# A change to a kernel

A Trainium2 kernel in Tile for eight cores. Each change is traced through the code before it is run; then its result is given, and at the end why.

## The inputs

From the reference program:

~~~python
D_MODEL = 1024
BATCH = 1
SEQ = 512
DEPTH = 2
GRID_W = 64
CTX_LEN = 256
N_MIXERS = 3
EPS = 1e-6
POOL_WINDOWS = (2, 4, 8, 16)
POOL_GROUPS = 4
POOL_GW = D_MODEL // POOL_GROUPS
HEAD_DIM = 128
N_HEADS = D_MODEL // HEAD_DIM
N_KV_HEADS = N_HEADS // 2
QKV_WIDTH = (N_HEADS + 2 * N_KV_HEADS) * HEAD_DIM
ROPE_BASE = 10000.0
Q_BLOCK = 128
CHUNK = 128
GMLP_HALF = 2 * D_MODEL
GMLP_GROUPS = 8
GMLP_GW = GMLP_HALF // GMLP_GROUPS
D_FF = 4 * D_MODEL
kernel_name = "hybrid_pool_gqa_gmlp_dit_block"
_drawn_inputs = setup_float32
def setup_float32(seed: int = 0) -> dict:
    key = jax.random.key(0)
    ks = jax.random.split(key, 24)
    f32 = jnp.float32
    D = D_MODEL
    nP, nA, nG = n_layers_of(0), n_layers_of(1), n_layers_of(2)
    def nrm(k, shape, s):
        return jax.random.normal(k, shape, f32) * s
    return {
        "x": nrm(ks[0], (BATCH, SEQ, D), 1.0),
        "c": nrm(ks[1], (BATCH, D), 1.0),
        "ctx": nrm(ks[2], (BATCH, CTX_LEN, D), 1.0),
        "c_ctx": nrm(ks[3], (D,), 1.0),
        "ada_w": nrm(ks[4], (DEPTH, D, 6 * D), 0.5 * D ** -0.5),
        "ada_b": nrm(ks[5], (DEPTH, 6 * D), 0.02),
        "norm_g": 1.0 + nrm(ks[6], (DEPTH, 2, D), 0.02),
        "mlp_w1": nrm(ks[7], (DEPTH, D, D_FF), D ** -0.5),
        "mlp_w2": nrm(ks[8], (DEPTH, D_FF, D), D_FF ** -0.5),
        "pool_w": nrm(ks[9], (nP, POOL_GROUPS, POOL_GW, POOL_GW), POOL_GW ** -0.5),
        "pool_scale": 1.0 + nrm(ks[10], (nP, D), 0.02),
        "attn_w_qkv": nrm(ks[11], (nA, D, QKV_WIDTH), D ** -0.5),
        "attn_w_o": nrm(ks[12], (nA, N_HEADS * HEAD_DIM, D), (N_HEADS * HEAD_DIM) ** -0.5),
        "attn_q_g": 1.0 + nrm(ks[13], (nA, HEAD_DIM), 0.02),
        "attn_k_g": 1.0 + nrm(ks[14], (nA, HEAD_DIM), 0.02),
        "gm_w_in": nrm(ks[15], (nG, D, 2 * GMLP_HALF), D ** -0.5),
        "gm_ln_g": 1.0 + nrm(ks[16], (nG, GMLP_HALF), 0.02),
        "gm_ln_b": nrm(ks[17], (nG, GMLP_HALF), 0.02),
        "gm_ws": nrm(ks[18], (nG, GMLP_GROUPS, CHUNK, CHUNK), CHUNK ** -0.5),
        "gm_bs": nrm(ks[19], (nG, GMLP_GROUPS, CHUNK), 0.02),
        "gm_w_out": nrm(ks[20], (nG, GMLP_HALF, D), GMLP_HALF ** -0.5),
        "final_g": 1.0 + nrm(ks[21], (D,), 0.02),
    }
def setup_float32(seed=0):
    import zlib
    import numpy as np
    out = dict(_drawn_inputs(seed))
    spreads = {}
    factors = {'ctx': 5.938,
     'norm_g': 4.136,
     'pool_scale': 8.0,
     'attn_q_g': 26.809,
     'attn_k_g': 28.134,
     'final_g': 7.471}
    for name, (base, spread) in spreads.items():
        noise = np.random.default_rng([zlib.crc32(name.encode()), seed]).standard_normal(out[name].shape)
        drawn = base * np.exp(spread * noise) if base else spread * noise
        out[name] = __import__('jax').numpy.asarray(drawn.astype(out[name].dtype))
    for name, factor in factors.items():
        out[name] = (out[name] * factor).astype(out[name].dtype)
    return out
def setup_inputs():
    return {k: jnp.asarray(v).astype(jnp.bfloat16) for k, v in setup_float32(0).items()}
~~~

## The kernel

This version passes the check below. Parts that the changes do not touch are left out, as marked.

~~~python
import numpy as np
import concourse.bass as bass
from concourse import mybir
from concourse.expressions import smax, smin
from concourse.masks import make_identity
F32 = mybir.dt.float32
BF16 = mybir.dt.bfloat16
F16 = mybir.dt.float16
ALU = mybir.AluOpType
# ... lines 10 to 16 stand in the diff
    return {
        "ada_w": (None, None, X),
        "ada_b": (None, X),
        "mlp_w1": (None, None, X),
        "mlp_w2": (None, X, None),
        "attn_w_o": (None, X, None),
    }
def pool_table():
    tab = np.zeros((8, 128, 5, 96), np.float32)
    for core in range(8):
        for length, own, halo, row0, col0 in ((512, 64, 80, 0, 0), (256, 32, 48, 80, 64)):
            start = min(max(own * core - 8, 0), length - halo)
            for i in range(own):
                pos = own * core + i
                for g, win in enumerate(WINDOWS):
                    lo, hi = max(pos - win // 2, 0), min(pos + win - win // 2, length)
                    tab[core, row0 + lo - start : row0 + hi - start, g, col0 + i] = 1.0 / (hi - lo)
                    tab[core, row0 + pos - start, g, col0 + i] -= 1.0
                tab[core, row0 + pos - start, 4, col0 + i] = 1.0
# ... lines 36 to 42 left out
    rot = np.zeros((128, 128))
    for base in (0, 64):
        for i in range(32):
            rot[base + 32 + i, base + i] = -1.0
            rot[base + i, base + 32 + i] = 1.0
    return np.concatenate([cos, sin, rot], 1).astype(np.float16)
def kernel(tc, ins, outs):
    nc = tc.nc
    out = outs[0]
    ptab_d = nc.inline_tensor(pool_table(), name="pool_table")
    rtab_d = nc.inline_tensor(rope_table(), name="rope_table")
    with (
        tc.sbuf_pool(name="const", bufs=1) as cp,
        tc.sbuf_pool(name="work", bufs=1) as wp,
        tc.sbuf_pool(name="rot", bufs=2) as rp,
        tc.psum_pool(name="ps", bufs=4) as pp,
        tc.psum_pool(name="ps2", bufs=2) as pp2,
    ):
        VAR = (0, 0, 1)
        def psum(name):
# ... lines 63 to 80 stand in the diff
        wqkv = const([128, 8, 3, 128], BF16, "wqkv")
        wo = const([128, 1024], BF16, "wo")
        rtab = const([128, 1152], F16, "rtab")
        poolw = const([128, 4, 2, 256], BF16, "poolw")
        idb = const([128, 128], BF16, "idb")
        idh = const([128, 128], F16, "idh")
        ones = const([128, 128], BF16, "ones")
# ... lines 88 to 94 stand in the diff
            nc.scalar.activation(dst, src, ACT.Ln, bias=epst[:])
            nc.scalar.activation(dst, dst, ACT.Exp, scale=-0.5)
        with (
            tc.collective(replica_groups=[list(range(8))], shared_outs=shared, sems=SEMS) as cc,
            tc.manual_schedule(),
        ):
            sems = list(cc.sems)
            def bcast(dst, src, **kw):
                sem = sems.pop(0)
                inc = cc.remote_dma_broadcast_einops(dst, src, remote_sem=sem, **kw)
                return lambda full: cc.wait_inc(sem, inc, acquire=[full])
            def gather(dst, src):
                bcast(dst[:].rearrange("p r k t -> p r (k t)"), src[:].rearrange("p k t -> p (k t)"),
                      repeat="R p f -> S p R f")(dst[:])
            def scatter(dst, src):
                bcast(dst[:], src[:].rearrange("p s d t -> p s (d t)"), rearrange="R p S f -> S p R f")(dst[:])
            def gate(t):
                nc.gpsimd.memset(t, 0.0)
            vecsrc = lambda ap: ap.rearrange("(a b) -> a b", b=128)
            adasrc = [ins["ada_w"][l, :, :].rearrange("(k p) n -> p k n", p=128) for l in range(2)]
            nc.sync.dma_start(out=S1[0:8, :], in_=vecsrc(ins["c"][0, :]))
            nc.scalar.dma_start(out=S1[8:16, :], in_=vecsrc(ins["c_ctx"][:]))
# ... lines 117 to 123 stand in the diff
            nc.vector.memset(ones_h[:], 1.0 / 128)
            make_identity(nc, idb[:])
            nc.vector.tensor_copy(idh[:], idb[:])
            pid = nc.gpsimd.partition_id()
            s_lat = smin(smax(pid * 64 - 8, 0), 432)
            s_ctx = smin(smax(pid * 32 - 8, 0), 208)
            nc.gpsimd.dma_start(out=xt[0:80, :], in_=ins["x"][0, bass.ds(s_lat, 80), :])
# ... lines 131 to 136 stand in the diff
            nc.vector.tensor_copy(cv[:], pc[:])
            ex = wp.tile([128, 16], F32, name="ex")
            nc.scalar.activation(ex[:], cv[:], ACT.Exp, scale=-1.0)
            nc.scalar.dma_start(out=S2[12:44, :], in_=ins["norm_g"][:, :, :].rearrange("l i (a b) -> (l i a) b", b=128))
            nc.scalar.dma_start(out=S2[44:52, :], in_=vecsrc(ins["pool_scale"][0, :]))
            nc.vector.tensor_scalar(ex[:], ex[:], 1.0, None, ALU.add)
            nc.vector.reciprocal(ex[:], ex[:])
            sil = wp.tile([128, 16], F32, name="sil")
            nc.vector.tensor_tensor(sil[:], cv[:], ex[:], ALU.mult)
            s4 = const([128, 8, 4], BF16, "s4")
            silv = sil[:].rearrange("p (v k) -> p k v", v=2)
            nc.vector.tensor_copy(s4[:, :, 0:2], silv)
            nc.vector.tensor_tensor(s4[:, :, 2:4], silv, s4[:, :, 0:2], ALU.subtract)
            def ada_mm(l, ps, pieces):
                for q in pieces:
                    for j in range(6):
                        for k in (2 * q, 2 * q + 1):
                            nc.tensor.matmul(
                                ps[:, 24 * q + 4 * j : 24 * q + 4 * j + 4],
                                adaw[l][:, k, 128 * j : 128 * j + 128], s4[:, k, :],
                                start=k == 2 * q, stop=k == 2 * q + 1,
                            )
            def ada_out(l, ps):
                tmp = wp.tile([128, 6, 2], F32, name=f"mt{l}")
                nc.vector.tensor_reduce(
                    tmp[:], ps[:, 0:96].rearrange("p (q j h v) -> p j v q h", q=4, j=6, h=2), AX.XY, ALU.add
                )
                md = const([128, 6, 2], F32, f"md{l}")
                nc.vector.tensor_tensor(
                    md[:], tmp[:], vec[:, 6 * l : 6 * l + 6].unsqueeze(2).broadcast_to((128, 6, 2)), ALU.add
                )
                bcast(
                    mods[l][:].rearrange("p (r j) v -> p r (j v)", r=8), md[:].rearrange("p j v -> p (j v)"),
                    repeat="R p f -> S p R f",
                )(mods[l][:])
            pa0 = psum("pa0")
            ada_mm(0, pa0, (0, 1, 2))
            scr = wp.tile([128, 1024], BF16, name="scr")
            ssx = wp.tile([128, 1], F32, name="ssx")
# ... lines 176 to 189 stand in the diff
                    pxT[:, k // 4, 96 * (k % 4) : 96 * (k % 4) + 96],
                    xt[:, 128 * k : 128 * k + 128], ptab[:, 4, :], start=True, stop=True,
                )
            xT = const([128, 8, 96], F32, "xT")
            xn = wp.tile([128, 1024], F16, name="xn")
            nc.vector.tensor_scalar(xn[:], xt[:], rx[:], None, ALU.mult)
            nc.scalar.activation(
# ... lines 197 to 204 stand in the diff
            gate(w1[0][0:1, 0, 0:1])
            gate(adaw[1][0:1, 0, 0:1])
            nc.sync.dma_start(out=w1[0][:], in_=ins["mlp_w1"][0, :, :].rearrange("(k p) n -> p k n", p=128))
            nc.sync.dma_start(out=adaw[1][:, 0:4, :], in_=adasrc[1][:, 0:4, :])
            ppT = psum2("ppT")
            for k in range(8):
                nc.tensor.matmul(
                    ppT[:, k // 4, 96 * (k % 4) : 96 * (k % 4) + 96],
                    xn[:, 128 * k : 128 * k + 128], ptab[:, k // 2, :], start=True, stop=True,
                )
            def chunk(l, q):
# ... lines 216 to 257 stand in the diff
            ppv = ppT[:, :, 0:384].rearrange("p a (b t) -> p a b t", t=96)
            pT = [None] * 3
            py = [None] * 3
            def pool_scale(s):
                pT[s] = wp.tile([128, 8, 32], F16, name=f"pT{s}")
                vmul(
                    pT[s][:].rearrange("p (a b) t -> p a b t", a=2), ppv[:, :, :, 32 * s : 32 * s + 32],
                    A0[:, :, VAR[s] : VAR[s] + 1].rearrange("p (a b) t -> p a b t", a=2).broadcast_to((128, 2, 4, 32)),
                )
            def pool_mm(s):
                py[s] = psum(f"py{s}")
                for dt in range(8):
                    for k in range(2):
                        nc.tensor.matmul(
                            py[s][:, 32 * dt : 32 * dt + 32],
                            poolw[:, dt // 2, k, 128 * (dt % 2) : 128 * (dt % 2) + 128],
                            pT[s][:, 2 * (dt // 2) + k, :], start=k == 0, stop=k == 1,
                        )
            pool_scale(0)
            pool_mm(0)
            pool_scale(1)
# ... lines 279 to 285 stand in the diff
            pool_mm(2)
            c0[1].residual(py[1])
            c0[0].finish()
            gate(w2[0][0:1, 0, 0:1])
            gate(adaw[1][0:1, 4, 0:1])
            nc.sync.dma_start(out=w2[0][:], in_=ins["mlp_w2"][0, :, :].rearrange("(k p) n -> p k n", p=128))
            nc.sync.dma_start(out=adaw[1][:, 4:8, :], in_=adasrc[1][:, 4:8, :])
            c0[1].stat()
            c0[2].residual(py[2])
            c0[1].finish()
            c0[2].stat()
            c0[2].finish()
            kv = pid // 2
            wsrc = ins["attn_w_qkv"][0, :, :].rearrange("(k p) n -> p k n", p=128)
            nc.gpsimd.dma_start(out=wqkv[:, :, 0, :], in_=wsrc[:, :, bass.ds(pid * 128, 128)])
            nc.gpsimd.dma_start(out=wqkv[:, :, 1, :], in_=wsrc[:, :, bass.ds(kv * 128 + 1024, 128)])
# ... lines 302 to 315 stand in the diff
                    nc.scalar.activation(r[:], ps[:, 0:256], ACT.Relu)
                    vmul(z[:, f], r[:], r[:])
                    hooks.get(("f", f), lambda: None)()
                part = rp.tile([128, 8, 8, 32], BF16, name="part", tag="part")
                for dt in range(8):
# ... lines 321 to 332 stand in the diff
                    nc.vector.tensor_copy(dst, src)
                else:
                    nc.scalar.activation(dst, src, ACT.Copy)
            pa1 = psum2("pa1")
            pa1v = pa1[:, 0, :]
            ada_mm(1, pa1v, (0, 1))
            c1 = [None] * 3
            AB = {}
            def ada1_tail():
                ada_mm(1, pa1v, (2, 3))
                ada_out(1, pa1v)
            def ada1_scales():
# ... lines 345 to 353 stand in the diff
                    rm = const([128, 128], F16, f"rm{i}")
                    nc.vector.tensor_scalar(rm[:], rtab[:, 1024:1152], gs[:], None, ALU.mult)
                    cm = const([128, 512], F16, f"cm{i}")
                    nc.vector.tensor_scalar(cm[:], rtab[:, 0:512], gs[:], None, ALU.mult)
                    rotm.append(rm)
                    cosm.append(cm)
# ... lines 360 to 376 stand in the diff
            w1.append(const([128, 8, 512], BF16, "w1_1", "wa"))
            w2.append(const([128, 4, 1024], BF16, "w2_1", "wb"))
            nc.sync.dma_start(out=w1[1][:], in_=ins["mlp_w1"][1, :, :].rearrange("(k p) n -> p k n", p=128))
            nc.sync.dma_start(out=w2[1][:], in_=ins["mlp_w2"][1, :, :].rearrange("(k p) n -> p k n", p=128))
# ... lines 381 to 394 stand in the diff
                return sq
            def head_stat(sq):
                ss = psum("hs")
                nc.tensor.matmul(ss[:, 0:256], ones_h[:], sq[:], start=True, stop=True)
                rs = rp.tile([128, 256], F32, name="hrs", tag="hrs")
                rsqrt_eps(rs[:], ss[:, 0:256])
                return rs
            def normed(ps, rs):
                xh = rp.tile([128, 256], F16, name="xh", tag="xh")
                vmul(xh[:], ps[:, 0:256], rs[:])
                return xh
            def rope(i, s, xh, dst):
                pr = psum("pr")
                nc.tensor.matmul(pr[:, 0:256], rotm[i][:], xh[:], start=True, stop=True)
                t1 = rp.tile([128, 256], F32, name="t1", tag="t1")
# ... lines 410 to 416 stand in the diff
                return vT
            def v_trans(s, vT):
                pt = pp.tile([128, 2, 128], BF16, name="ptv", tag="one")
# ... lines 420 to 451 stand in the diff
                    nc.tensor.matmul(
                        sc[:, i, 0:384], qT[t // 2][:, 128 * (t % 2) : 128 * (t % 2) + 128],
                        kT[:, 384 * i : 384 * i + 384], start=True, stop=True,
                    )
                return sc
            def softmax(sc):
                scv = sc[:, :, 0:384]
                nm = rp.tile([128, 1], F32, name="nm")
                nc.vector.tensor_reduce(nm[:], scv, AX.XY, ALU.max, negate=True)
                p = rp.tile([128, 768], F16, name="p")
                sm = rp.tile([128, 1], F32, name="sm")
                nc.scalar.activation(
                    p[:].rearrange("p (a b) -> p a b", a=2), scv, ACT.Exp, bias=nm[:], accum_out=sm[:]
                )
                return p, sm
            def diag(sm):
                rsm = rp.tile([128, 1], F32, name="rsm")
                nc.vector.reciprocal(rsm[:], sm[:])
                D = rp.tile([128, 128], F16, name="D")
                nc.vector.tensor_scalar(D[:], idh[:], rsm[:], None, ALU.mult)
                return D
            def trans(p, D):
                pTs = rp.tile([128, 6, 128], BF16, name="pTs")
                for half in range(2):
                    pt = psum("ptr")
                    for i in range(3):
                        kk = 3 * half + i
                        nc.tensor.matmul(
                            pt[:, 128 * i : 128 * i + 128], p[:, 128 * kk : 128 * kk + 128], D[:],
                            start=True, stop=True,
                        )
                    dst = pTs[:, 3 * half : 3 * half + 3].rearrange("p a b -> p (a b)")
                    if half:
                        nc.vector.tensor_copy(dst, pt[:, 0:384])
# ... lines 486 to 573 stand in the diff
~~~

## The check

Each version is built for the chip and then run in the instruction-level simulator with its race detector on. The run must end, and the outputs must be finite and agree with the reference within bounds. A version can fail by a data race, a semaphore race, a deadlock, NaN or inf, wrong values, a read of memory that it has not written, or a refusal by the build. The simulator fills memory that was never written with NaN and refuses most reads of bytes that still belong to an earlier tile. Tile gives a tile its slot at its first write; tiles of one tag take their slots in the order in which the code first writes them, while other ready work may be reordered; a deadlock over slots is found when the kernel is built.

## Change 1, to the kernel above

~~~diff
--- before.py
+++ after.py
@@ -10,7 +10,7 @@
 ACT = mybir.ActivationFunctionType
 AX = mybir.AxisListType
 EPS = 1e-6
-SEMS = 19
+SEMS = 27
 WINDOWS = (2, 4, 8, 16)
 def input_shard_spec():
     X = ("core_a", "core_b", "hbm")
@@ -63,18 +63,20 @@
             return pp.tile([128, 512], F32, name=name, tag="one")
         def psum2(name):
             return pp2.tile([128, 2, 512], F32, name=name, tag="two")
-        def kt(ps):
-            return ps[:, 0:256].rearrange("p (k t) -> p k t", k=8)
+        def kt(ps, n):
+            return ps[:, 0 : 8 * n].rearrange("p (k t) -> p k t", k=8)
         def const(shape, dt, name, tag=None):
             return cp.tile(shape, dt, name=name, **({"tag": tag} if tag else {}))
         mods = [const([128, 48, 2], F32, f"mods{l}") for l in range(2)]
-        m_all = [[const([128, 8, 8, 32], F16, f"m{i}_all{s}") for s in range(n)] for i, n in ((0, 3), (1, 2))]
+        m_all = [const([128, 8, 8, 32], F16, f"m0_all{s}") for s in range(3)]
+        m1_all = [const([128, 8, 8, 16], F16, f"m1_all{t}") for t in range(4)]
         a_all = [const([128, 8, 8, 32], F16, f"a_all{s}") for s in range(3)]
-        rcv = [[const([128, 8, 256], BF16, f"rcv{l}{s}") for s in range(n)] for l, n in ((0, 3), (1, 2))]
-        rcvo = [const([128, 8, 256], BF16, f"rcvo{s}") for s in range(2)]
-        fin = const([64, 8, 1024], BF16, "fin")
-        finv = [fin[0:32], fin[32:64]]
-        shared = [t[:] for t in (*mods, *m_all[0], *m_all[1], *a_all, *rcv[0], *rcv[1], *rcvo)] + finv
+        rcv = [const([128, 8, 256], BF16, f"rcv{s}") for s in range(3)]
+        rcvo = [const([128, 8, 128], BF16, f"rcvo{t}") for t in range(4)]
+        rcv1 = [const([128, 8, 128], BF16, f"rcv1{t}") for t in range(4)]
+        fin = const([112, 8, 1024], BF16, "fin")
+        finv = [fin[32 * t : 32 * t + 16] for t in range(4)]
+        shared = [t[:] for t in (*mods, *m_all, *m1_all, *a_all, *rcv, *rcvo, *rcv1)] + finv
         adaw = [const([128, 8, 768], BF16, f"adaw{l}") for l in range(2)]
         w1 = [const([128, 8, 512], BF16, "w1_0", "wa")]
         w2 = [const([128, 4, 1024], BF16, "w2_0", "wb")]
@@ -88,7 +90,8 @@
         ones_h = const([128, 128], BF16, "ones_h")
         epst = const([128, 1], F32, "epst")
         S1 = const([16, 128], BF16, "S1")
-        S2 = const([62, 128], BF16, "S2")
+        S2 = const([52, 128], BF16, "S2")
+        S3 = const([10, 128], BF16, "S3")
         xt = const([128, 1024], BF16, "xt")
         ptab = const([128, 5, 96], F16, "ptab")
         def rsqrt_eps(dst, src):
@@ -117,7 +120,6 @@
             nc.scalar.preload_act_table_set("natural_log_exp_and_others")
             for kk in range(3):
                 nc.sync.dma_start(out=adaw[0][:, 2 * kk : 2 * kk + 2, :], in_=adasrc[0][:, 2 * kk : 2 * kk + 2, :])
-            nc.sync.dma_start(out=poolw[:], in_=ins["pool_w"][0, :, :, :].rearrange("g (k p) d -> p g k d", p=128))
             nc.scalar.dma_start(out=S2[0:12, :], in_=ins["ada_b"][:, :].rearrange("l (a b) -> (l a) b", b=128))
             nc.vector.memset(epst[:], EPS)
             nc.vector.memset(ones[:], 1.0 / 1024)
@@ -131,6 +133,7 @@
             nc.gpsimd.dma_start(out=xt[80:128, :], in_=ins["ctx"][0, bass.ds(s_ctx, 48), :])
             nc.gpsimd.dma_start(out=ptab[:].rearrange("p a b -> p (a b)"), in_=ptab_d[bass.ds(pid * 128, 128), :])
             nc.gpsimd.dma_start(out=adaw[0][:, 6:8, :], in_=adasrc[0][:, 6:8, :])
+            nc.gpsimd.dma_start(out=poolw[:], in_=ins["pool_w"][0, :, :, :].rearrange("g (k p) d -> p g k d", p=128))
             pc = pp.tile([128, 16], BF16, name="pc", tag="one")
             nc.tensor.transpose(pc[:], S1[:], idb[0:16, 0:16])
             cv = const([128, 16], F32, "cv")
@@ -176,14 +179,11 @@
             nc.scalar.activation(scr[:], xt[:], ACT.Square, scale=1.0 / 32, accum_out=ssx[:])
             rx = wp.tile([128, 1], F32, name="rx")
             rsqrt_eps(rx[:], ssx[:])
-            nc.scalar.dma_start(out=S2[52:53, :], in_=ins["attn_q_g"][:, :])
-            nc.scalar.dma_start(out=S2[53:54, :], in_=ins["attn_k_g"][:, :])
-            nc.scalar.dma_start(out=S2[54:62, :], in_=vecsrc(ins["final_g"][:]))
-            vec = const([128, 62], F32, "vec")
+            vec = const([128, 52], F32, "vec")
             normg = lambda l, i: vec[:, 12 + 16 * l + 8 * i : 20 + 16 * l + 8 * i]
             psc = vec[:, 44:52]
-            qg, kg = vec[:, 52:53], vec[:, 53:54]
-            fg = vec[:, 54:62]
+            vec3 = const([128, 10], F32, "vec3")
+            qg, kg, fg = vec3[:, 0:1], vec3[:, 1:2], vec3[:, 2:10]
             pxT = psum2("pxT")
             for k in range(8):
                 nc.tensor.matmul(
@@ -197,8 +197,8 @@
                 xT[:].rearrange("p (a b) t -> p a b t", a=2),
                 pxT[:, :, 0:384].rearrange("p a (b t) -> p a b t", t=96), ACT.Copy,
             )
-            pv = pp.tile([128, 62], BF16, name="pv", tag="one")
-            nc.tensor.transpose(pv[:], S2[:], idb[0:62, 0:62])
+            pv = pp.tile([128, 52], BF16, name="pv", tag="one")
+            nc.tensor.transpose(pv[:], S2[:], idb[0:52, 0:52])
             nc.vector.tensor_copy(vec[:], pv[:])
             ada_mm(0, pa0, (3,))
             ada_out(0, pa0)
@@ -216,42 +216,46 @@
                 return mods[l][:, 8 * q : 8 * q + 8, :]
             def gscale(l, i, q, name):
                 t = const([128, 8, 2], F32, name)
-                nc.vector.tensor_scalar(t[:], chunk(l, q), 1.0, None, ALU.add)
-                nc.vector.tensor_tensor(t[:], t[:], normg(l, i).unsqueeze(2).broadcast_to((128, 8, 2)), ALU.mult)
+                nc.vector.scalar_tensor_tensor(
+                    t[:], chunk(l, q), 1.0, normg(l, i).unsqueeze(2).broadcast_to((128, 8, 2)), ALU.add, ALU.mult
+                )
                 return t
-            def ch(sc, s):
-                return sc[:, :, VAR[s] : VAR[s] + 1].broadcast_to((128, 8, 32))
+            def ch(sc, var, n):
+                return sc[:, :, var : var + 1].broadcast_to((128, 8, n))
             def vmul(dst, a, b):
                 nc.vector.tensor_tensor(dst, a, b, ALU.mult)
             def vadd(dst, a, b):
                 nc.vector.tensor_tensor(dst, a, b, ALU.add)
             class Chain:
-                def __init__(self, s, name, G, h_prev, A, B, dst):
-                    self.s, self.name, self.G, self.h_prev, self.A, self.B, self.dst = s, name, G, h_prev, A, B, dst
-                    self.h = const([128, 8, 32], F32, f"h{name}")
+                def __init__(self, n, var, name, G, h_prev, A, B, dst):
+                    self.n, self.var, self.name, self.G, self.h_prev = n, var, name, G, h_prev
+                    self.A, self.B, self.dst = A, B, dst
+                    self.h = const([128, 8, n], F32, f"h{name}")
                 def residual(self, ps):
-                    vmul(self.h[:], kt(ps), ch(self.G, self.s))
+                    n = self.n
+                    vmul(self.h[:], kt(ps, n), ch(self.G, self.var, n))
                     vadd(self.h[:], self.h[:], self.h_prev)
-                    self.sq = rp.tile([128, 8, 32], BF16, name="sq", tag="sq")
+                    self.sq = rp.tile([128, 8, n], BF16, name="sq", tag=f"sq{n}")
                     nc.scalar.activation(self.sq[:], self.h[:], ACT.Square)
-                    self.u = rp.tile([128, 8, 32], F32, name="u", tag="u")
-                    vmul(self.u[:], self.h[:], ch(self.A, self.s))
+                    self.u = rp.tile([128, 8, n], F32, name="u", tag=f"u{n}")
+                    vmul(self.u[:], self.h[:], ch(self.A, self.var, n))
                 def stat(self):
+                    n = self.n
                     ps = psum(f"ss{self.name}")
                     for k in range(8):
-                        nc.tensor.matmul(ps[:, 0:32], ones[:], self.sq[:, k, :], start=k == 0, stop=k == 7)
-                    self.rs = rp.tile([128, 32], F32, name="rs", tag="rs")
-                    rsqrt_eps(self.rs[:], ps[:, 0:32])
+                        nc.tensor.matmul(ps[:, 0:n], ones[:], self.sq[:, k, :], start=k == 0, stop=k == 7)
+                    self.rs = rp.tile([128, n], F32, name="rs", tag=f"rs{n}")
+                    rsqrt_eps(self.rs[:], ps[:, 0:n])
                 def finish(self):
-                    rb = self.rs[:].unsqueeze(1).broadcast_to((128, 8, 32))
-                    m = rp.tile([128, 8, 32], F16, name="m", tag="m")
-                    vmul(self.u[:], self.u[:], rb)
-                    vadd(m[:], self.u[:], ch(self.B, self.s))
+                    n = self.n
+                    m = rp.tile([128, 8, n], F16, name="m", tag=f"m{n}")
+                    vmul(self.u[:], self.u[:], self.rs[:].unsqueeze(1).broadcast_to((128, 8, n)))
+                    vadd(m[:], self.u[:], ch(self.B, self.var, n))
                     gather(self.dst, m)
-            def reduce_pe(buf, name):
+            def reduce_pe(buf, name, n):
                 ps = psum(f"red{name}")
                 for r in range(8):
-                    nc.tensor.matmul(ps[:, 0:256], idb[:], buf[:, r, :], start=r == 0, stop=r == 7)
+                    nc.tensor.matmul(ps[:, 0 : 8 * n], idb[:], buf[:, r, :], start=r == 0, stop=r == 7)
                 return ps
             A0 = gscale(0, 0, 1, "A0")
             Gp = const([128, 8, 2], F32, "Gp")
@@ -279,7 +283,10 @@
             pool_mm(1)
             vmul(Gp[:], chunk(0, 2), psc.unsqueeze(2).broadcast_to((128, 8, 2)))
             A1 = gscale(0, 1, 4, "A1")
-            c0 = [Chain(s, f"0{s}", Gp, xT[:, :, 32 * s : 32 * s + 32], A1, chunk(0, 3), m_all[0][s]) for s in range(3)]
+            c0 = [
+                Chain(32, VAR[s], f"0{s}", Gp, xT[:, :, 32 * s : 32 * s + 32], A1, chunk(0, 3), m_all[s])
+                for s in range(3)
+            ]
             c0[0].residual(py[0])
             c0[0].stat()
             pool_scale(2)
@@ -302,14 +309,17 @@
             nc.gpsimd.dma_start(out=wqkv[:, :, 2, :], in_=wsrc[:, :, bass.ds(kv * 128 + 1536, 128)])
             gate(rtab[0:1, 0:1])
             nc.sync.dma_start(out=rtab[:], in_=rtab_d[:, :])
-            def mlp(l, s, hooks):
+            nc.sync.dma_start(out=S3[0:1, :], in_=ins["attn_q_g"][:, :])
+            nc.sync.dma_start(out=S3[1:2, :], in_=ins["attn_k_g"][:, :])
+            nc.sync.dma_start(out=S3[2:10, :], in_=vecsrc(ins["final_g"][:]))
+            def mlp0(s, hooks):
                 z = rp.tile([128, 4, 256], BF16, name="z", tag="z")
                 for f in range(4):
                     ps = psum("pz")
                     pvw = ps[:, 0:256].rearrange("p (r t) -> p r t", r=8)
                     for k in range(8):
                         nc.tensor.matmul(
-                            pvw, w1[l][:, k, 128 * f : 128 * f + 128], m_all[l][s][:, :, k, :],
+                            pvw, w1[0][:, k, 128 * f : 128 * f + 128], m_all[s][:, :, k, :],
                             start=k == 0, stop=k == 7,
                         )
                     r = rp.tile([128, 256], F32, name="relu", tag="relu")
@@ -321,12 +331,12 @@
                     ps = psum("po")
                     for f in range(4):
                         nc.tensor.matmul(
-                            ps[:, 0:256], w2[l][:, f, 128 * dt : 128 * dt + 128], z[:, f],
+                            ps[:, 0:256], w2[0][:, f, 128 * dt : 128 * dt + 128], z[:, f],
                             start=f == 0, stop=f == 3,
                         )
                     copy_to(part[:, :, dt, :], ps, dt)
                     hooks.get(("d", dt), lambda: None)()
-                scatter(rcv[l][s], part)
+                scatter(rcv[s], part)
             def copy_to(dst, ps, i):
                 src = ps[:, 0:256].rearrange("p (r t) -> p r t", r=8)
                 if i % 2:
@@ -345,9 +355,15 @@
                 AB[2] = gscale(1, 0, 1, "A2")
                 AB[3] = gscale(1, 1, 4, "A3")
                 for s in range(3):
-                    c1[s] = Chain(s, f"1{s}", chunk(0, 5), c0[s].h[:], AB[2], chunk(1, 0), a_all[s])
+                    c1[s] = Chain(32, VAR[s], f"1{s}", chunk(0, 5), c0[s].h[:], AB[2], chunk(1, 0), a_all[s])
             rotm, cosm = [], []
+            fdiag = const([128, 8, 128], BF16, "fdiag")
             def rope_consts():
+                pg = pp.tile([128, 10], BF16, name="pg", tag="one")
+                nc.tensor.transpose(pg[:], S3[:], idb[0:10, 0:10])
+                nc.vector.tensor_copy(vec3[:], pg[:])
+                for k in range(8):
+                    nc.vector.tensor_scalar(fdiag[:, k, :], idb[:], fg[:, k : k + 1], None, ALU.mult)
                 for i, g in enumerate((qg, kg)):
                     gs = const([128, 1], F32, f"gs{i}")
                     nc.vector.tensor_scalar(gs[:], g, 128.0 ** -0.5 if i == 0 else 1.0, None, ALU.mult)
@@ -360,17 +376,17 @@
             def load1():
                 gate(wo[0:1, 0:1])
                 nc.sync.dma_start(out=wo[:], in_=ins["attn_w_o"][0, :, :])
-            mlp(0, 0, {("f", 3): ada1_tail})
-            mlp(0, 1, {
+            mlp0(0, {("f", 3): ada1_tail})
+            mlp0(1, {
                 ("f", 0): ada1_scales,
-                ("f", 3): lambda: c1[0].residual(reduce_pe(rcv[0][0], "00")),
+                ("f", 3): lambda: c1[0].residual(reduce_pe(rcv[0], "00", 32)),
                 ("d", 1): lambda: c1[0].stat(),
                 ("d", 3): lambda: c1[0].finish(),
             })
             load1()
-            mlp(0, 2, {
-                ("f", 0): rope_consts,
-                ("f", 3): lambda: c1[1].residual(reduce_pe(rcv[0][1], "01")),
+            mlp0(2, {
+                ("f", 2): rope_consts,
+                ("f", 3): lambda: c1[1].residual(reduce_pe(rcv[1], "01", 32)),
                 ("d", 1): lambda: c1[1].stat(),
                 ("d", 3): lambda: c1[1].finish(),
             })
@@ -381,14 +397,12 @@
             qT = [const([128, 256], F16, f"qT{s}") for s in range(2)]
             kT = const([128, 768], F16, "kT")
             V = const([128, 6, 128], BF16, "V")
-            def project(s, c):
-                ps = psum(f"pj{s}{c}")
+            def project(ps, s, c):
                 for k in range(8):
                     nc.tensor.matmul(
                         ps[:, 0:256].rearrange("p (r t) -> p r t", r=8), wqkv[:, k, c, :], a_all[s][:, :, k, :],
                         start=k == 0, stop=k == 7,
                     )
-                return ps
             def square(ps):
                 sq = rp.tile([128, 256], BF16, name="hsq", tag="hsq")
                 nc.scalar.activation(sq[:], ps[:, 0:256], ACT.Square)
@@ -410,7 +424,11 @@
                 vmul(t1[:], xh[:], cosm[i][:, 256 * s : 256 * s + 256])
                 t2 = rp.tile([128, 256], F32, name="t2", tag="t2")
                 vmul(t2[:], pr[:, 0:256], rtab[:, 512 + 256 * s : 768 + 256 * s])
-                vadd(dst, t1[:], t2[:])
+                three = lambda t: t.rearrange("p (r u t) -> p r u t", r=8, u=2)
+                if i:
+                    vadd(dst, t1[:], t2[:])
+                else:
+                    vadd(dst.rearrange("p (u r t) -> p r u t", r=8, u=2), three(t1[:]), three(t2[:]))
             def v_copy(ps):
                 vT = rp.tile([128, 256], BF16, name="vT", tag="vT")
                 nc.scalar.activation(vT[:], ps[:, 0:256], ACT.Copy)
@@ -420,32 +438,50 @@
                 for i in range(2):
                     nc.tensor.transpose(pt[:, i, :], vT[:, 128 * i : 128 * i + 128], idb[:])
                 nc.vector.tensor_copy(V[:, 2 * s : 2 * s + 2, :], pt[:])
-            def qkv_lat(s, mid):
-                pk = project(s, 1)
-                sqk = square(pk)
-                pq = project(s, 0)
-                rk = head_stat(sqk)
-                xk = normed(pk, rk)
-                sqq = square(pq)
-                pvv = project(s, 2)
-                rope(1, s, xk, kT[:, 256 * s : 256 * s + 256])
-                rq = head_stat(sqq)
-                vT = v_copy(pvv)
-                xq = normed(pq, rq)
-                mid()
-                rope(0, s, xq, qT[s][:])
-                v_trans(s, vT)
-            qkv_lat(0, lambda: c1[2].residual(reduce_pe(rcv[0][2], "02")))
+            pj = [psum2(f"pj{s}") for s in range(2)]
+            pk = [pj[s][:, 0, :] for s in range(2)]
+            pq = [pj[s][:, 1, :] for s in range(2)]
+            pvs = [None] * 3
+            def project_v(s):
+                pvs[s] = psum(f"pvs{s}")
+                project(pvs[s], s, 2)
+                return v_copy(pvs[s])
+            kd = lambda s: kT[:, 256 * s : 256 * s + 256]
+            project(pk[0], 0, 1)
+            sqk = square(pk[0])
+            project(pq[0], 0, 0)
+            sqq = square(pq[0])
+            rk = head_stat(sqk)
+            vT0 = project_v(0)
+            xk = normed(pk[0], rk)
+            rq = head_stat(sqq)
+            project(pk[1], 1, 1)
+            sqk = square(pk[1])
+            rope(1, 0, xk, kd(0))
+            xq = normed(pq[0], rq)
+            c1[2].residual(reduce_pe(rcv[2], "02", 32))
+            project(pq[1], 1, 0)
+            sqq = square(pq[1])
+            rk = head_stat(sqk)
+            rope(0, 0, xq, qT[0][:])
             c1[2].stat()
             c1[2].finish()
-            qkv_lat(1, lambda: None)
-            pk = project(2, 1)
-            sqk = square(pk)
-            pvv = project(2, 2)
+            vT1 = project_v(1)
+            xk = normed(pk[1], rk)
+            rq = head_stat(sqq)
+            v_trans(0, vT0)
+            rope(1, 1, xk, kd(1))
+            xq = normed(pq[1], rq)
+            v_trans(1, vT1)
+            rope(0, 1, xq, qT[1][:])
+            pkc = psum("pkc")
+            project(pkc, 2, 1)
+            sqk = square(pkc)
+            vT2 = project_v(2)
             rk = head_stat(sqk)
-            kn = normed(pk, rk)
-            nc.vector.tensor_scalar(kT[:, 512:768], kn[:], kg, None, ALU.mult)
-            v_trans(2, v_copy(pvv))
+            kn = normed(pkc, rk)
+            nc.vector.tensor_scalar(kd(2), kn[:], kg, None, ALU.mult)
+            v_trans(2, vT2)
             def scores(t):
                 sc = psum2("sc")
                 for i in range(2):
@@ -486,88 +522,144 @@
                     else:
                         nc.scalar.activation(dst, pt[:, 0:384], ACT.Copy)
                 return pTs
-            oT = [const([128, 256], BF16, f"oT{s}") for s in range(2)]
             def attend(t, pTs):
                 po = psum("poT")
                 for kk in range(6):
                     nc.tensor.matmul(po[:, 0:128], V[:, kk], pTs[:, kk], start=kk == 0, stop=kk == 5)
-                nc.vector.tensor_copy(oT[t // 2][:, 128 * (t % 2) : 128 * (t % 2) + 128], po[:, 0:128])
-            def out_proj(s):
-                part = rp.tile([128, 8, 8, 32], BF16, name="part", tag="part")
-                for dt in range(8):
+                oT = rp.tile([128, 128], BF16, name="oT", tag="oT")
+                nc.scalar.activation(oT[:], po[:, 0:128], ACT.Copy)
+                return oT
+            def copy_half(part, ps, half):
+                src = ps[:].rearrange("p (d r t) -> p r d t", d=4, r=8)
+                dst = part[:, :, 4 * half : 4 * half + 4, :]
+                if half:
+                    nc.vector.tensor_copy(dst, src)
+                else:
+                    nc.scalar.activation(dst, src, ACT.Copy)
+            def out_proj(t, oT):
+                part = rp.tile([128, 8, 8, 16], BF16, name="parto", tag="parto")
+                for half in range(2):
                     ps = psum("pw")
-                    nc.tensor.matmul(
-                        ps[:, 0:256], wo[:, 128 * dt : 128 * dt + 128], oT[s][:], start=True, stop=True
+                    for i in range(4):
+                        dt = 4 * half + i
+                        nc.tensor.matmul(
+                            ps[:, 128 * i : 128 * i + 128], wo[:, 128 * dt : 128 * dt + 128], oT[:],
+                            start=True, stop=True,
+                        )
+                    copy_half(part, ps, half)
+                scatter(rcvo[t], part)
+            def mlp1(t, hooks):
+                hook = lambda *key: [fn() for fn in hooks.get(key, ())]
+                z = rp.tile([128, 4, 128], BF16, name="z1", tag="z1")
+                for g in range(2):
+                    ps = psum("pz1")
+                    for i in range(2):
+                        f = 2 * g + i
+                        pvw = ps[:, 128 * i : 128 * i + 128].rearrange("p (r t) -> p r t", r=8)
+                        for k in range(8):
+                            nc.tensor.matmul(
+                                pvw, w1[1][:, k, 128 * f : 128 * f + 128], m1_all[t][:, :, k, :],
+                                start=k == 0, stop=k == 7,
+                            )
+                    r = rp.tile([128, 256], F32, name="relu", tag="relu")
+                    nc.scalar.activation(r[:], ps[:, 0:256], ACT.Relu)
+                    vmul(z[:, 2 * g : 2 * g + 2].rearrange("p a b -> p (a b)"), r[:], r[:])
+                    hook("f", g)
+                part = rp.tile([128, 8, 8, 16], BF16, name="parto", tag="parto")
+                for half in range(2):
+                    ps = psum("po1")
+                    for i in range(4):
+                        dt = 4 * half + i
+                        for f in range(4):
+                            nc.tensor.matmul(
+                                ps[:, 128 * i : 128 * i + 128], w2[1][:, f, 128 * dt : 128 * dt + 128], z[:, f],
+                                start=f == 0, stop=f == 3,
+                            )
+                    copy_half(part, ps, half)
+                    hook("d", half)
+                scatter(rcv1[t], part)
+            class Last:
+                def __init__(self, t):
+                    self.t = t
+                def residual(self):
+                    ps = reduce_pe(rcv1[self.t], f"1{self.t}", 16)
+                    hf = rp.tile([128, 8, 16], F32, name="h4", tag="h4")
+                    vmul(hf[:], kt(ps, 16), ch(chunk(1, 5), 0, 16))
+                    self.h = rp.tile([128, 8, 16], BF16, name="h4b", tag="h4b")
+                    vadd(self.h[:], hf[:], c2[self.t].h[:])
+                    self.sq = rp.tile([128, 8, 16], BF16, name="sq", tag="sq16")
+                    nc.scalar.activation(self.sq[:], self.h[:], ACT.Square)
+                def stat(self):
+                    pot = psum2("pot")
+                    for k in range(8):
+                        nc.tensor.matmul(
+                            pot[0:16, k // 4, 128 * (k % 4) : 128 * (k % 4) + 128],
+                            self.h[:, k, :], fdiag[:, k, :], start=True, stop=True,
+                        )
+                    ps = psum("ssf")
+                    for k in range(8):
+                        nc.tensor.matmul(ps[0:16, 0:1], self.sq[:, k, :], ones[:, 0:1], start=k == 0, stop=k == 7)
+                    rs = rp.tile([16, 1], F32, name="rsf", tag="rsf")
+                    nc.scalar.activation(rs[:], ps[0:16, 0:1], ACT.Ln, bias=epst[0:16])
+                    nc.scalar.activation(rs[:], rs[:], ACT.Exp, scale=-0.5)
+                    self.pot, self.rs = pot, rs
+                def store(self):
+                    t = self.t
+                    ot = ots[32 * t : 32 * t + 16]
+                    nc.vector.tensor_scalar(ot[:, 0:512], self.pot[0:16, 0, :], self.rs[:], None, ALU.mult)
+                    nc.scalar.activation(ot[:, 512:1024], self.pot[0:16, 1, :], ACT.Copy, scale=self.rs[:])
+                    bcast(finv[t], ot, repeat="R p f -> S p R f")(finv[t])
+                    nc.sync.dma_start(
+                        out=out[0, :, :].rearrange("(r s p) f -> s p r f", s=4, p=16)[t], in_=finv[t]
                     )
-                    copy_to(part[:, :, dt, :], ps, dt)
-                scatter(rcvo[s], part)
-            c2 = [Chain(s, f"2{s}", chunk(1, 2), c1[s].h[:], AB[3], chunk(1, 3), m_all[1][s]) for s in range(2)]
+            ots = const([112, 1024], BF16, "ots")
+            c2 = [
+                Chain(
+                    16, 0, f"2{t}", chunk(1, 2), c1[t // 2].h[:, :, 16 * (t % 2) : 16 * (t % 2) + 16],
+                    AB[3], chunk(1, 3), m1_all[t],
+                )
+                for t in range(4)
+            ]
+            last = [Last(t) for t in range(4)]
+            red = lambda t: c2[t].residual(reduce_pe(rcvo[t], f"o{t}", 16))
             sc0, sc1 = scores(0), scores(1)
             p0 = softmax(sc0)
+            p1 = softmax(sc1)
             D0 = diag(p0[1])
-            p1 = softmax(sc1)
+            t0 = trans(p0[0], D0)
             sc2 = scores(2)
+            p2 = softmax(sc2)
             D1 = diag(p1[1])
-            t0 = trans(p0[0], D0)
-            p2 = softmax(sc2)
+            o0 = attend(0, t0)
+            t1 = trans(p1[0], D1)
+            out_proj(0, o0)
             sc3 = scores(3)
-            t1 = trans(p1[0], D1)
-            attend(0, t0)
-            attend(1, t1)
-            out_proj(0)
             p3 = softmax(sc3)
             D2 = diag(p2[1])
+            o1 = attend(1, t1)
+            t2 = trans(p2[0], D2)
+            out_proj(1, o1)
+            red(0)
             D3 = diag(p3[1])
-            t2 = trans(p2[0], D2)
+            o2 = attend(2, t2)
+            c2[0].stat()
             t3 = trans(p3[0], D3)
-            attend(2, t2)
-            attend(3, t3)
-            out_proj(1)
-            c2[0].residual(reduce_pe(rcvo[0], "o0"))
-            c2[0].stat()
+            out_proj(2, o2)
             c2[0].finish()
-            c2[1].residual(reduce_pe(rcvo[1], "o1"))
+            red(1)
+            o3 = attend(3, t3)
             c2[1].stat()
+            out_proj(3, o3)
             c2[1].finish()
-            class Last:
-                def __init__(self, s):
-                    self.s = s
-                def residual(self):
-                    ps = reduce_pe(rcv[1][self.s], f"1{self.s}")
-                    h = rp.tile([128, 8, 32], F32, name="h4", tag="h4")
-                    vmul(h[:], kt(ps), ch(chunk(1, 5), 0))
-                    vadd(h[:], h[:], c2[self.s].h[:])
-                    self.sq = rp.tile([128, 8, 32], BF16, name="sq", tag="sq")
-                    nc.scalar.activation(self.sq[:], h[:], ACT.Square)
-                    self.u = rp.tile([128, 8, 32], F32, name="u", tag="u")
-                    vmul(self.u[:], h[:], fg.unsqueeze(2).broadcast_to((128, 8, 32)))
-                stat = Chain.stat
-                name = "f"
-                def norm(self):
-                    self.hf = rp.tile([128, 8, 32], BF16, name="hf", tag="hf")
-                    vmul(self.hf[:], self.u[:], self.rs[:].unsqueeze(1).broadcast_to((128, 8, 32)))
-                def store(self):
-                    s = self.s
-                    pot = pp.tile([32, 8, 128], BF16, name="pot", tag="one")
-                    for k in range(8):
-                        nc.tensor.transpose(pot[:, k, :], self.hf[:, k, :], idb[:])
-                    ot = const([64, 1024], BF16, f"ot{s}")
-                    sl = slice(32 * s, 32 * s + 32)
-                    nc.vector.tensor_copy(ot[sl, 0:512], pot[:, 0:4].rearrange("p k d -> p (k d)"))
-                    nc.scalar.activation(ot[sl, 512:1024], pot[:, 4:8].rearrange("p k d -> p (k d)"), ACT.Copy)
-                    bcast(finv[s], ot[sl, :], repeat="R p f -> S p R f")(finv[s])
-                    nc.sync.dma_start(
-                        out=out[0, :, :].rearrange("(r s p) f -> s p r f", s=2, p=32)[s], in_=finv[s]
-                    )
-            last = [Last(0), Last(1)]
-            mlp(1, 0, {})
-            mlp(1, 1, {
-                ("f", 3): last[0].residual,
-                ("d", 1): last[0].stat,
-                ("d", 2): last[0].norm,
-                ("d", 3): last[0].store,
-            })
-            last[1].residual()
-            last[1].stat()
-            last[1].norm()
-            last[1].store()
+            red(2)
+            c2[2].stat()
+            c2[2].finish()
+            mlp1(0, {("f", 0): [lambda: red(3)], ("f", 1): [c2[3].stat, c2[3].finish]})
+            mlp1(1, {})
+            mlp1(2, {("f", 0): [last[0].residual], ("f", 1): [last[0].stat], ("d", 0): [last[0].store]})
+            mlp1(3, {("f", 0): [last[1].residual], ("f", 1): [last[1].stat], ("d", 0): [last[1].store, last[2].residual]})
+            last[2].stat()
+            last[2].store()
+            last[3].residual()
+            last[3].stat()
+            last[3].store()
~~~

### Trace

1. Hunks in order.
- `SEMS` goes from 19 to 27. `m1_all`, `rcvo`, `rcv1` become four 16-token buffers each, and `fin` becomes [112, 8, 1024].
- `S2` shrinks to 52 rows and a new `S3` has 10. `poolw` loads on gpsimd. `vec` splits into `vec` and `vec3`.
- `gscale` is fused, `Chain` takes `n` and `var`, and tags become `sq{n}`, `u{n}`, `rs{n}`, `m{n}`.
- `mlp` becomes `mlp0`, `fdiag` is added, and `rope_consts` moves to `("f", 2)`.
- q rope writes a permuted `qT`. QKV is reordered, with `pk` and `pq` on `pj` in tag "two".
- `out_proj`, `mlp1` and `Last` run on four blocks, and the stores use `ots`.

2. Semaphores. Do 27 pops meet 27 entries? The shared list is 2+3+4+3+3+4+4 = 23, plus four `finv`, which is 27. The calls are `ada_out` 2, c0 3, `mlp0` 3, c1 3, `out_proj` 4, c2 4, `mlp1` 4 and `store` 4, also 27. Each semaphore carries one broadcast, so no increment can meet another's wait.

3. S2, S3 and poolw. `S2` rows 0:12, 12:44 and 44:52 are all loaded before `nc.tensor.transpose(pv[:], S2[:], idb[0:52, 0:52])`. `S3` rows 0, 1 and 2:10 are loaded on sync before `rope_consts`, which transposes `S3` to `pg` and fills `vec3` before `gs` and `fdiag` read it. The later `kg` read is further down. `poolw` has one writer, emitted before `pool_mm(0)`. No read precedes its writer.

4. Chain arithmetic. The fused `gscale` computes (chunk + 1)·norm, as before. With n = 16, `kt` takes 128 columns as [8, 16], and `reduce_pe` writes 128 columns from `buf[:, r, :]`, whose width is 128. `h_prev` for t = 3 is `c1[1].h[:, :, 16:32]`. Shapes agree.

5. Does the q permutation match the new blocks? `dst.rearrange("p (u r t) -> p r u t", r=8, u=2)` gives t = 16, and the inputs split 256 as (r u t). Block t = 2s+u then holds 16 tokens from each of eight cores. `out_proj` columns are (r, 16), and `copy_half` turns (d r t) into `part[:, r, d, t]`. Rank r receives its own 16 tokens, which residual block t expects. The output row is 64r + 16t + p, which is exactly `(r s p)` with s = 4. The order holds to the end.

6. PSUM space and slots. Tag "one" has four one-bank slots and tag "two" two two-bank slots, eight banks in all. Tag "two" runs pxT, ppT, pa1, pj0, pj1, sc0, sc1, sc2, sc3, then four pots. pj1 follows pa1, whose reader `ada_out(1)` is earlier. sc2 follows `softmax(sc0)`, and sc3 follows `softmax(sc1)`. pot 2 follows `last[0].store`. In tag "one", the longest overlap near `pkc` is pkc, pvs2 and hs, three of four. In the scheduling order no first write waits for a later reader.

7. Two-slot SBUF tags. p2 reuses p0 after `t0`, and p3 reuses p1 after `t1`. D2 follows `trans(p0[0], D0)`, and D3 follows `trans(p1[0], D1)`. `hsq` three is written after `head_stat(sqk)` of the first. vT2 follows `v_trans(0, vT0)`. sq16 three, in `red(2)`, follows `c2[0].stat()`. h4b three follows `last[0].stat`. `parto` three waits only for a local send. No cycle appears.

8. Accumulation groups. `mlp1` puts two groups in one bank, and `po1` four, but the loops close each group before the next `start`. The Trainium skill's PSUM page says `first_mm` clears bits and not data, so finished groups keep their sums. Bank conflicts: `pk` and `pq` sit in separate banks of `pj`, so ACT squaring `pk[0]` does not meet PE writing `pq[0]`.

9. The final block. `pot[0:16, k // 4, ...]` is `h[:, k, :]` transposed by `fdiag`, giving h·fg in token rows. `ps[0:16, 0:1]` sums squares times 1/1024. `rs` is then per partition, as both scalings need. For t = 3 the outputs start at partition 96 with 16 rows. DVE inputs are pot in PSUM and rs in SBUF, both at partition 0. The ACT Copy takes a [16, 1] `scale`; the ScalarE page allows pointer scale. The four `finv` slices are rows 0:16, 32:48, 64:80 and 96:112, which are disjoint.

10. Hook order. `red(3)` follows `out_proj(3)`. `last[0].residual` runs in `mlp1(2)`, after scatter 0. `last[2].residual` runs in `mlp1(3)` after scatter 2. m1_all[3] is gathered during `mlp1(0)`. Each broadcast depends only on earlier ones, and every core follows the same order, so there is no cross-core ring.

11. SBUF bytes per partition.
- Shared buffers total 78592.
- adaw 24576, w1 and w2 slots 16384, wqkv 6144, wo 2048, rtab 2304 and poolw 4096 bring it to 134144.
- Identities, ones, S tiles, xt, ptab, small vectors and xT bring it to about 142900.
- Chain h tiles 8192, rope constants 2624, fdiag 2048, qT/kT/V 4096 and ots 2048 bring it to about 161900.
- The work pool adds about 5950, and the rotating pool 2 × 22592 = 45184.

With every tile rounded to 32 bytes the sum is about 213056; unrounded it is about 212590. The Trainium skill's SBUF page gives approximately 208 KiB, or 212992, after the scratch. The passing code stands at about 206430. The question stays open: the sum straddles the limit by tens to hundreds of bytes, and the exact reserve is not printed.

12. Weighing. Semaphores, slots, layouts and operands all close. The riskiest new access is the remote write into `fin` at rows 96:112 with its store, which closes with `bcast(finv[t], ot, ...)(finv[t])` ahead of the DMA. The one open fault is space, which would be a refusal by the build; the printed lines leave it undecided at the margin. The forecast is a narrow pass.

Verdict before the run: it passes the check (chance of passing: 57 in 100).

### Result

The version was refused by the build.

~~~text
ValueError: Not enough space for pool "rot" with 44.125 kb per partition, max_allocated=0 in MemoryType.SB. There was 43.90625 kb per partition left
Pool allocated at kernel.py:69
~~~

## Trying a fix

Step 11 left this fault open: its 45184 bytes for the rotating pool are the message's 44.125 kb, and 43.90625 kb leaves it 224 bytes short. A repair must free that much; `scr` is dead before `xn` begins, so one `wp` slot can hold both.

~~~diff
--- before.py
+++ after.py
@@ -175,5 +175,5 @@
             pa0 = psum("pa0")
             ada_mm(0, pa0, (0, 1, 2))
-            scr = wp.tile([128, 1024], BF16, name="scr")
+            scr = wp.tile([128, 1024], BF16, name="scr", tag="wide")
             ssx = wp.tile([128, 1], F32, name="ssx")
             nc.scalar.activation(scr[:], xt[:], ACT.Square, scale=1.0 / 32, accum_out=ssx[:])
@@ -192,5 +192,5 @@
                 )
             xT = const([128, 8, 96], F32, "xT")
-            xn = wp.tile([128, 1024], F16, name="xn")
+            xn = wp.tile([128, 1024], F16, name="xn", tag="wide")
             nc.vector.tensor_scalar(xn[:], xt[:], rx[:], None, ALU.mult)
             nc.scalar.activation(
~~~

Sharing one slot frees 2048 bytes, so about 45.9 kb stands against 44.125 kb. `scr` is written only by the Square activation and never read; `xn` already needs `rx`, which needs that activation's `ssx`, so the slot adds no cycle. The chance left over is for a fault that the refusal hid, such as the last block's partition-96 writes, the Copy with a per-partition `scale`, or a remote race. Chance of passing: 77 in 100.

The patched version passed the check.

The run confirms that the build accepts the layout and that outputs and race checks hold in the simulator; it was not run on a chip. The patch cures the fault for the check: sharing the slot frees 2048 bytes and leaves 1824 spare beside the rotating pool. It gives up no part of the change and no overlap, because `xn` already waits, through `rx` and `ssx`, for the activation that writes `scr`.

## Why change 1 failed

The rule is that the pool "rot" must fit in what "const" and "work" leave of each SBUF partition, with every tile padded to 32 bytes.

In the passing kernel one slot of every `rp` tag sums to 18912 bytes, so the pool took 37824 and the change adds 7360: the `sq16`, `u16`, `rs16` and `m16` family, `z1`, `parto`, `oT`, `h4b` and `rsf` arrive beside the 32-token tags, while `hf` goes and `h4` halves. "const" shrinks by 736: `fdiag`, `S3` and `vec3` come in, while `vec` loses 32 padded bytes, `oT` leaves and one `ots` replaces two `ot` tiles. Net growth is 6624 bytes. Only 6400 were free before the change, and that slack had protected these lines.

On a chip. The build refuses this version, so no program exists and nothing reaches a chip.

The trace in hindsight. Step 11 had the answer and did not take it. Its padded total, 213056, was 64 bytes over 212992, yet it offered an unrounded 212590 beside it and said "The question stays open". Tile pads SBUF tiles to 32 bytes per partition, so only the padded total counts. Step 12 nevertheless forecast "a narrow pass".

If the limit is 212992, "const" and "work" took 168032 bytes, while the printed tiles sum to 167872. The printed lines do not explain the difference of 160 bytes, which only deepens the shortfall.

The run of the patched version showed no second fault. It keeps the semaphores, layouts and operands that the trace closed.

To carry over. When a change splits work into smaller blocks and adds new tags to a two-buffer pool beside the old ones, sum every tag padded to 32 bytes and doubled. If the padded total exceeds the 208 KiB that the Trainium skill's SBUF page gives, forecast a refusal, however small the excess.
